# A change to a kernel

A Trainium2 kernel in Tile. Each change is traced through the code before it is run; then its result is given, and at the end why.

## The inputs

From the reference program:

~~~python
D_MODEL = 1024
BATCH = 1
SEQ = 1024
DEPTH = 1
RET_HEADS = 4
RET_HEAD_DIM = 128
RET_WIDTH = RET_HEADS * RET_HEAD_DIM
RET_CHUNK = 128
ROPE_BASE = 10000.0
SGU_GROUPS = 4
SGU_GROUP_DIM = 128
SGU_WIDTH = SGU_GROUPS * SGU_GROUP_DIM
SGU_CHUNK = 128
MIX_WIDTH = RET_WIDTH + SGU_WIDTH
PROJ_WIDTH = 4 * RET_WIDTH + 2 * SGU_WIDTH
D_FF = 2816
CONV_WIDTH = 3
EPS = 1e-6
kernel_name = "hymba_style_retention_sgu_convffn"
_first_inputs = setup_inputs
_narrow_inputs = setup_inputs
_drawn_inputs = setup_inputs
def setup_inputs(seed: int = 0) -> dict:
    key = jax.random.key(seed)
    ks = jax.random.split(key, 16)
    f32 = jnp.float32
    nrm = lambda k, shape, scale: jax.random.normal(k, shape, f32) * scale
    return {
        "x": nrm(ks[0], (BATCH, SEQ, D_MODEL), 1.0),
        "mix_norm_g": 1.0 + nrm(ks[1], (DEPTH, D_MODEL), 0.01),
        "w_in": nrm(ks[2], (DEPTH, D_MODEL, PROJ_WIDTH), D_MODEL ** -0.5),
        "ret_norm_g": 1.0 + nrm(ks[3], (DEPTH, RET_WIDTH), 0.01),
        "sgu_ln_g": 1.0 + nrm(ks[4], (DEPTH, SGU_GROUPS, SGU_GROUP_DIM), 0.01),
        "sgu_ln_b": nrm(ks[5], (DEPTH, SGU_GROUPS, SGU_GROUP_DIM), 0.01),
        "sgu_w_s": nrm(ks[6], (DEPTH, SGU_GROUPS, SGU_CHUNK, SGU_CHUNK), SGU_CHUNK ** -0.5),
        "sgu_b_s": 1.0 + nrm(ks[7], (DEPTH, SGU_GROUPS, SGU_CHUNK), 0.01),
        "w_out": nrm(ks[8], (DEPTH, MIX_WIDTH, D_MODEL), MIX_WIDTH ** -0.5),
        "ffn_norm_g": 1.0 + nrm(ks[9], (DEPTH, D_MODEL), 0.01),
        "w_up": nrm(ks[10], (DEPTH, D_MODEL, 2 * D_FF), D_MODEL ** -0.5),
        "conv_w": nrm(ks[11], (DEPTH, CONV_WIDTH, 2 * D_FF), CONV_WIDTH ** -0.5),
        "conv_b": nrm(ks[12], (DEPTH, 2 * D_FF), 0.01),
        "w_down": nrm(ks[13], (DEPTH, D_FF, D_MODEL), D_FF ** -0.5),
        "final_norm_g": 1.0 + nrm(ks[14], (D_MODEL,), 0.01),
    }
def setup_inputs(seed=0):
    import zlib
    import numpy as np
    out = dict(_first_inputs(seed))
    spreads = {}
    factors = {'mix_norm_g': 5.241,
     'ret_norm_g': 8.0,
     'sgu_ln_g': 8.0,
     'sgu_ln_b': 8.0,
     'sgu_b_s': 8.0,
     'ffn_norm_g': 8.0,
     'conv_b': 8.0,
     'final_norm_g': 5.738}
    for name, (base, spread) in spreads.items():
        noise = np.random.default_rng([zlib.crc32(name.encode()), seed]).standard_normal(out[name].shape)
        drawn = base * np.exp(spread * noise) if base else spread * noise
        out[name] = __import__('jax').numpy.asarray(drawn.astype(out[name].dtype))
    for name, factor in factors.items():
        out[name] = (out[name] * factor).astype(out[name].dtype)
    return out
def setup_inputs(seed=0):
    out = dict(_narrow_inputs(seed))
    wider = {'ret_norm_g': 8.2,
     'sgu_ln_g': 11.4,
     'sgu_ln_b': 10.43,
     'sgu_b_s': 8.06,
     'ffn_norm_g': 5.55,
     'conv_b': 5.52,
     'final_norm_g': 6.42}
    for name, times in wider.items():
        mean = out[name].mean()
        out[name] = (mean + times * (out[name] - mean)).astype(out[name].dtype)
    return out
def setup_inputs(seed=0):
    import zlib
    import numpy as np
    out = dict(_drawn_inputs(seed))
    spreads = {}
    factors = {}
    for name, (base, spread) in spreads.items():
        noise = np.random.default_rng([zlib.crc32(name.encode()), seed]).standard_normal(out[name].shape)
        drawn = base * np.exp(spread * noise) if base else spread * noise
        out[name] = __import__('jax').numpy.asarray(drawn.astype(out[name].dtype))
    for name, factor in factors.items():
        out[name] = (out[name] * factor).astype(out[name].dtype)
    return out
~~~

## The kernel

This version passes the check below.

~~~python
import math
from contextlib import ExitStack
import numpy as np
import concourse.bass as bass
import concourse.tile as tile
from concourse import mybir
from concourse._compat import with_exitstack
F32 = mybir.dt.float32
F32R = mybir.dt.float32r
AF = mybir.ActivationFunctionType
ALU = mybir.AluOpType
P = 128
D = 1024
S = 1024
KT = D // P
NCH = S // P
NH = 4
NG = 4
FF = 2816
FT = FF // P
HALF = 512
EPS = 1e-6
PAIR = (P, 2, HALF)
KH = FT // 2
NB = 4 * KH
def host_constants():
    f = np.float32
    half = P // 2
    inv = np.power(10000.0, -np.arange(half) / half).astype(f)
    ang = (np.arange(S, dtype=f)[:, None] * inv[None, :]).astype(f)
    cos, sin = np.cos(ang).astype(f), np.sin(ang).astype(f)
    cosT = np.concatenate([cos.T, cos.T], 0)
    sinT = np.concatenate([sin.T, -sin.T], 0)
    lg = np.log(f(1.0) - np.power(f(2.0), f(-5.0) - np.arange(NH, dtype=f))).astype(f)
    pos = np.arange(P, dtype=f)
    diff = pos[None, :] - pos[:, None]
    scale = f(P ** -0.5)
    dm = np.where(diff[None] >= 0, np.exp(lg[:, None, None] * np.maximum(diff, f(0))[None]), f(0)).astype(f)
    maskT = (dm * scale).transpose(1, 0, 2)
    kdec = (np.exp(lg[:, None] * (f(P) - f(1) - pos)[None]).astype(f) * scale).T
    qdec = np.exp(lg[:, None] * (pos + f(1))[None]).astype(f)
    cdec = np.exp(lg * f(P)).astype(f)
    tri = (pos[:, None] <= pos[None, :]).astype(f)
    return {
        "mq": np.ascontiguousarray(np.stack([maskT, np.broadcast_to(qdec[None], (P, NH, P))], 2).astype(f)),
        "rope": np.ascontiguousarray(np.stack([cosT, sinT], 1).astype(f)),
        "kdec": np.ascontiguousarray(kdec.astype(f)),
        "tri": tri,
        "ident": np.eye(P, dtype=f),
        "cdec": [float(c) for c in cdec],
    }
HC = host_constants()
VEC = {"g1": (0, 8), "g2": (8, 8), "gf": (16, 8), "gr": (24, 4), "lng": (28, 4), "kdec": (32, 4), "cw": (36, 132), "cb": (168, 44)}
NVEC = 212
@with_exitstack
def decoder_layer(ctx, tc, io, out):
    nc = tc.nc
    cp = ctx.enter_context(tc.tile_pool(name="cp", bufs=1))
    up = ctx.enter_context(tc.tile_pool(name="up", bufs=38))
    hp = ctx.enter_context(tc.tile_pool(name="hp", bufs=4))
    wp = ctx.enter_context(tc.tile_pool(name="wp", bufs=3))
    sp = ctx.enter_context(tc.tile_pool(name="sp", bufs=2))
    pp = ctx.enter_context(tc.tile_pool(name="pp", bufs=4, space=bass.MemoryType.PSUM))
    dp = ctx.enter_context(tc.tile_pool(name="dp", bufs=1, space=bass.MemoryType.DRAM))
    def U(name, dt=F32, shape=(P, 1024)):
        return up.tile(list(shape), dt, tag="u", name=name)
    def H(name, shape=(P, 512)):
        return hp.tile(list(shape), F32, tag="h", name=name)
    def A(name):
        return pp.tile([P, HALF], F32, tag="acc", name=name, bufs=5)
    def M(name, shape=(P, 512)):
        return pp.tile(list(shape), F32, tag="sm", name=name, bufs=3)
    def W(name):
        return wp.tile([P, 8, P], F32, tag="w", name=name, bufs=4)
    vec = cp.tile([P, NVEC], F32, name="vec")
    ident = cp.tile([P, P], F32, name="ident")
    ones = cp.tile([P, P], F32, name="ones")
    tri = cp.tile([P, P], F32, name="tri")
    epst = cp.tile([P, 1], F32, name="epst")
    mhalf = cp.tile([P, 8], F32, name="mhalf")
    rc1 = cp.tile([P, 8], F32, name="rc1")
    def V(key, j=None):
        o, n = VEC[key]
        return vec[:, o:o + n] if j is None else vec[:, o + j:o + j + 1]
    hs = lambda t, h: t[:, h * HALF:(h + 1) * HALF]
    cut = lambda n: slice(n * P, (n + 1) * P)
    def split_w(src, name, tile=None, eng=None):
        n = src.shape[1]
        if tile:
            wh, wl = tile(name + "h"), tile(name + "l")
        else:
            wh = wp.tile([P, 8, P], F32R, tag="wh", name=name + "h")
            wl = wp.tile([P, 8, P], F32R, tag="wl", name=name + "l")
        nc.scalar.activation(wh[:, :n], src, AF.Copy)
        (eng or nc.vector).tensor_tensor(wl[:, :n], src, wh[:, :n].bitcast(F32), ALU.subtract)
        return wh, wl
    def split_dma(src, name):
        h, l = [wp.tile([P, 8, P], F32R, tag=f"w{x}", name=name + x) for x in "hl"]
        nc.gpsimd.dma_start(h, src)
        nc.scalar.activation(l, h.bitcast(F32), AF.Copy, scale=-1.0)
        nc.gpsimd.dma_start(l, src, accum_op=ALU.add)
        return h, l
    def load_w(src, name, n=KT, tile=None):
        w = W(name)
        nc.sync.dma_start(w[:, :n], src)
        return split_w(w[:, :n], name, tile)
    def split(src, name):
        h, l = U(name + "h", F32R, src.shape), U(name + "l", F32R, src.shape)
        nc.scalar.activation(h, src, AF.Copy)
        nc.vector.tensor_tensor(l, src, h.bitcast(F32), ALU.subtract)
        return h, l
    def mm(ps, w, r):
        wh, wl = w
        n = len(r)
        for k in range(n):
            rh, rl = r[k]
            for t, (a, b) in enumerate(((wh, rh), (wh, rl), (wl, rh))):
                a = a[k] if isinstance(a, list) else a[:, k]
                nc.tensor.matmul(ps, a, b, start=(k == 0 and t == 0), stop=(k == n - 1 and t == 2))
    def product(ps, w, r, start, part=None):
        wh, wl = w
        n = len(r)
        todo = [(wh, k, b) for k in range(n) for b in r[k]] + [(wl, k, r[k][0]) for k in range(n)]
        for i, (a, k, b) in list(enumerate(todo))[part or slice(None)]:
            nc.tensor.matmul(ps, a[:, k], b, start=(start and i == 0), stop=(i == 3 * n - 1), skip_group_check=not start)
    def UW(name):
        return U(name, F32, (P, 8, P))
    class Unit:
        def __init__(u, ws, R, name, tile=W, kh=4):
            u.wa, u.wb = ws
            u.kh = kh
            u.a = [u.wa[:, o:o + kh] for o in (0, kh)] if not isinstance(u.wa, list) else u.wa
            u.R, u.name, u.tile = R, name, tile
        def sub(u, o, a, b, op=ALU.subtract, eng=None):
            (eng or nc.vector).tensor_tensor(o, a, b, op)
        def prep(u, src, key, eng=None):
            h, l = split_w(src, u.name + key, eng=eng)
            return [(h[:, o:o + u.kh], l[:, o:o + u.kh]) for o in range(0, src.shape[1], u.kh)]
        def prep_a(u, eng=None):
            u.La = u.prep(u.wa, "a", eng)
        def sums_s(u, eng=None):
            k = u.kh
            u.s = s = u.tile(u.name + "s")[:, :2 * k]
            u.sub(s[:, :k], u.wb[:, :k], u.wb[:, k:], ALU.add, eng)
            u.sub(s[:, k:], s[:, :k], u.a[0], eng=eng)
        def split_s(u):
            u.Ls = u.prep(u.s, "b")
        def prep_s(u):
            u.sums_s()
            u.split_s()
        def sums_t(u, eng=None):
            k = u.kh
            u.t = t = u.tile(u.name + "t")[:, :2 * k]
            u.sub(t[:, k:], u.s[:, k:], u.a[1], eng=eng)
            u.sub(t[:, :k], u.a[0], u.wb[:, :k], eng=eng)
        def split_t(u):
            u.Lt = u.prep(u.t, "c")
        def prep_t(u):
            u.sums_t()
            u.split_t()
        def prep_b(u):
            u.Lb = u.prep(u.wb[:, u.kh:], "d")[0]
        def m1(u, bank=A):
            u.X = bank(u.name + "X")
            product(u.X, u.La[0], u.R["R11"], True)
        def n1(u):
            u.s1 = H(u.name + "p1")
            nc.scalar.activation(u.s1, u.X, AF.Copy)
        def m2(u):
            u.Z = A(u.name + "Z")
            product(u.Z, u.La[1], u.R["R21"], True)
        def n2(u):
            u.ra = U(u.name + "ra")
            u.sub(hs(u.ra, 0), u.Z, u.s1, ALU.add)
        def m5(u):
            u.Y = A(u.name + "Y")
            product(u.Y, u.Ls[0], u.R["T1"], True)
        def n5(u):
            u.s5 = H(u.name + "p5")
            nc.scalar.activation(u.s5, u.Y, AF.Copy, scale=-1.0)
        def m6(u):
            product(u.X, u.Ls[1], u.R["T2"], False)
        def n6(u):
            u.s6 = H(u.name + "p6")
            nc.scalar.activation(u.s6, u.X, AF.Copy)
        def m3(u):
            product(u.Y, u.Lt[1], u.R["R22"], False)
        def n3(u):
            u.sub(hs(u.ra, 1), u.s6, u.Y)
        def m7(u):
            product(u.X, u.Lt[0], u.R["T3"], False)
        def n7(u):
            u.rb = U(u.name + "rb")
            u.sub(hs(u.rb, 1), u.X, u.s5, ALU.add)
        def m4(u):
            product(u.X, u.Lb, u.R["T4"], False)
        def n4(u):
            nc.scalar.activation(hs(u.rb, 0), u.X, AF.Copy)
        def p(u, i, *k):
            getattr(u, f"m{i}")(*k)
            getattr(u, f"n{i}")()
    def load_pair(srcs, name, tile=W):
        ws = [tile(f"{name}w{j}")[:, :src.shape[1]] for j, src in enumerate(srcs)]
        for w, src in zip(ws, srcs):
            nc.sync.dma_start(w, src)
        return ws
    def finish(u):
        u.prep_s()
        u.p(5)
        u.p(6)
        u.prep_t()
        u.p(3)
        u.p(7)
        u.prep_b()
        u.p(4)
        return u.ra, u.rb
    def unit(srcs, R, name):
        u = Unit(load_pair(srcs, name), R, name)
        if name[0] == "u":
            h, l = split_dma(srcs[0], name + "a")
            u.La = [(h[:, o:o + 4], l[:, o:o + 4]) for o in (0, 4)]
        else:
            u.prep_a()
        u.p(1)
        u.p(2)
        return finish(u)
    def block(R, key, parts):
        R[key] = []
        for j, p in enumerate(parts):
            h, l = split(p, f"{key}{j}")
            R[key] += [(h[:, m], l[:, m]) for m in range(p.shape[1])]
    def sub2(eng, o, a, b):
        for j in range(2):
            eng.tensor_tensor(o[j], a[j], b[j], ALU.subtract)
    def both(us, *names):
        for n in names:
            for u in us:
                u.p(n) if isinstance(n, int) else getattr(u, n)()
    wk = [H(f"wk0{j}", (P, 4, P)) for j in range(2)]
    wq, wsv = W("wq0"), W("wsv0")
    wv, wg = UW("wv0"), UW("wg0")
    raw = [[U(f"x{half}{j}", F32, PAIR) for j in range(4)] for half in range(2)]
    r11, r21, r12, r22 = raw[0][:2], raw[0][2:], raw[1][:2], raw[1][2:]
    nc.vector.memset(ones, 1.0)
    nc.vector.memset(epst, EPS)
    nc.vector.memset(mhalf, -0.5)
    with tc.manual_schedule(engines={mybir.EngineType.SP}):
        def ldx(half, j):
            nc.sync.dma_start(raw[half][j], io["xT"][:, 2 * j:2 * j + 2, half * HALF:(half + 1) * HALF])
        nc.sync.dma_start(vec, io["vec"])
        nc.sync.dma_start(wk[0], io["w_in"][:, 4, :4])
        ldx(0, 0)
        ldx(0, 1)
        nc.sync.dma_start(wk[1], io["w_in"][:, 4, 4:])
        nc.sync.dma_start(wv, io["w_in"][:, 8])
        ldx(0, 2)
        ldx(0, 3)
        nc.sync.dma_start(wsv, io["w_in"][:, 20])
        ldx(1, 0)
        ldx(1, 1)
        nc.sync.dma_start(wq, io["w_in"][:, 0])
        ldx(1, 2)
        ldx(1, 3)
        nc.sync.dma_start(wg, io["w_in"][:, 12])
    R = {k: [] for k in ("R11", "R21", "T1", "T2", "R22", "T3", "T4")}
    def hi_lo(key, t, j=None):
        h, l = [U(f"{key}{len(R[key])}{i}", F32R, PAIR) for i in "hl"]
        if j is None:
            nc.scalar.activation(h, t, AF.Copy)
            nc.vector.tensor_tensor(l, t, h.bitcast(F32), ALU.subtract)
        else:
            for m in range(2):
                nc.scalar.activation(h[:, m], t[:, m], AF.Identity, scale=V("g1", 2 * j + m))
            for m in range(2):
                nc.vector.scalar_tensor_tensor(l[:, m], t[:, m], V("g1", 2 * j + m), h[:, m].bitcast(F32), ALU.mult, ALU.subtract)
        R[key] += [(h[:, m], l[:, m]) for m in range(2)]
    def gain(t, j):
        for m in range(2):
            nc.scalar.activation(t[:, m], t[:, m], AF.Identity, scale=V("g1", 2 * j + m))
    def combine(o, x, j, y, op=ALU.subtract):
        for m in range(2):
            nc.vector.scalar_tensor_tensor(o[:, m], x[:, m], V("g1", 2 * j + m), y[:, m], ALU.mult, op)
    a0, b0 = us = [Unit([wk, wq], R, "A0"), Unit([wv, wg], R, "B0", UW)]
    g0 = Unit([wsv, None], R, "G0")
    def split_a(u, j):
        h, l = split_w(u.a[j], f"{u.name}a{j}")
        u.La += [(h, l)]
    xn = []
    ss1 = sp.tile([P, 8], F32, tag="ss", name="ss1")
    def load_xn(a, b):
        for n in range(a, b):
            xn.append(U(f"xn{n}"))
            nc.sync.dma_start(xn[n], io["xN"][:, n])
    def squares(a, b):
        for n in range(a, b):
            nc.scalar.activation(xn[n], xn[n], AF.Square, accum_out=ss1[:, n:n + 1])
    with tc.manual_schedule(engines={mybir.EngineType.PE, mybir.EngineType.DVE, mybir.EngineType.Activation}):
        a0.La = []
        split_a(a0, 0)
        hi_lo("R11", r11[0], 0)
        hi_lo("R11", r11[1], 1)
        a0.m1()
        split_a(a0, 1)
        b0.prep_a()
        b0.m1()
        hi_lo("R21", r21[0], 2)
        a0.n1()
        hi_lo("R21", r21[1], 3)
        a0.m2()
        g0.prep_a()
        b0.n1()
        b0.m2()
        gain(r12[0], 0)
        combine(r11[0], r11[0], 0, r12[0])
        a0.n2()
        gain(r12[1], 1)
        g0.m1(M)
        hi_lo("T1", r11[0])
        combine(r11[1], r11[1], 1, r12[1])
        b0.n2()
        a0.sums_s()
        hi_lo("T1", r11[1])
        g0.n1()
        g0.m2()
        a0.split_s()
        a0.m5()
        b0.sums_s()
        g0.n2()
        load_xn(0, 3)
        b0.split_s()
        for j in range(2):
            combine(r11[j], r22[j], 2 + j, r11[j], ALU.add)
        a0.n5()
        b0.m5()
        for j in range(2):
            hi_lo("T2", r11[j])
        b0.n5()
        a0.m6()
        hi_lo("R22", r22[0], 2)
        a0.sums_t()
        hi_lo("R22", r22[1], 3)
        b0.m6()
        a0.split_t()
        b0.sums_t()
        b0.split_t()
        for j in range(2):
            combine(r12[j], r22[j], 2 + j, r12[j])
        a0.n6()
        b0.n6()
        a0.m3()
        b0.m3()
        hi_lo("T3", r12[0])
        hi_lo("T3", r12[1])
        a0.n3()
        a0.m7()
        for j in range(2):
            combine(r21[j], r21[j], 2 + j, r11[j])
        a0.prep_b()
        b0.n3()
        hi_lo("T4", r21[0])
        b0.m7()
        a0.n7()
        hi_lo("T4", r21[1])
        b0.prep_b()
        a0.m4()
        b0.n7()
        squares(0, 3)
        b0.m4()
        a0.n4()
        b0.n4()
    load_xn(3, NCH)
    rope = [U("cosR"), U("sinR")]
    nc.sync.dma_start(ident, io["ident"])
    for j in range(2):
        nc.sync.dma_start(rope[j], io["rope"][:, j])
    nc.sync.dma_start(tri, io["tri"])
    early = [(u.ra, u.rb) for u in us]
    def rstd_columns(ss, width, name):
        n = ss.shape[1]
        ms = sp.tile([P, 8], F32, tag="ms", name=name + "ms")
        nc.vector.tensor_scalar(ms[:, :n], ss, 1.0 / width, EPS, ALU.mult, ALU.add)
        rc = sp.tile([P, 8], F32, tag="rc", name=name + "rc")
        nc.gpsimd.tensor_tensor(rc[:, :n], ms[:, :n], mhalf[:, :n], ALU.pow)
        return rc
    squares(3, NCH)
    nc.vector.tensor_copy(rc1, rstd_columns(ss1, D, "r1"))
    rb1 = U("rb1")
    dg = U("dg", F32, (P, 8, P))
    nc.vector.tensor_tensor(dg, ident.unsqueeze(1).to_broadcast([P, 8, P]), rc1.unsqueeze(2).to_broadcast([P, 8, P]), ALU.mult)
    for half in range(2):
        ps = M(f"r1bc{half}")
        nc.tensor.matmul(ps, ones, dg[:, half * 4:(half + 1) * 4], start=True, stop=True)
        nc.scalar.activation(hs(rb1, half), ps, AF.Copy)
    for j in range(2):
        nc.vector.tensor_tensor(rope[j], rope[j], rb1, ALU.mult)
    mixd = dp.tile([P, 8, S], F32, name="mixd")
    chunks = lambda t: t.rearrange("p (n c) -> p n c", c=P)
    def rotate(t, b):
        nc.vector.tensor_tensor(b[0:64], t[64:128], rope[1][64:128], ALU.mult)
        nc.vector.tensor_tensor(b[64:128], t[0:64], rope[1][0:64], ALU.mult)
        nc.vector.tensor_tensor(t, t, rope[0], ALU.mult)
        nc.gpsimd.tensor_tensor(t, t, b, ALU.add)
    def small4(name, f, n=4):
        ps = M(name, (P, 4, P))
        for j in range(n):
            f(ps[:, j], j)
        return ps
    def mixed(half):
        cols = slice(half * HALF, (half + 1) * HALF)
        rows = [(0, 2), (4, 6), (2, 3), (6, 7)]
        ld = [U(f"mr{half}{a}", F32, (P, b - a, HALF)) for a, b in rows]
        for t, (a, b) in zip(ld, rows):
            nc.sync.dma_start(t, mixd[:, a:b, cols])
        res = []
        for t, (a, b) in zip(ld, rows):
            hi, lo = split(t, f"mx{half}{a}")
            res += [(hi[:, m], lo[:, m]) for m in range(b - a)]
        return res
    MIX = [0, 1, 4, 5, 2, 6, 3, 7]
    for h in range(NH):
        hc = sp.tile([P, 4, P], F32, tag="hc", name=f"hc{h}")
        nc.sync.dma_start(hc[:, 0:2], io["mq"][:, h])
        kT, qT = early[0] if h == 0 else unit([io["w_in"][:, 4 + h], io["w_in"][:, h]], R, f"A{h}")
        kn, sT = U(f"kn{h}", F32, (P, 8, P)), U(f"sT{h}", F32, (P, 8, P))
        rotate(kT, kn.rearrange("p a b -> p (a b)"))
        rotate(qT, sT.rearrange("p a b -> p (a b)"))
        for half in range(2):
            pk = small4(f"pk{h}{half}", lambda o, j: nc.tensor.transpose(o, kT[:, cut(half * 4 + j)], ident))
            nc.scalar.activation(kn[:, half * 4:half * 4 + 4], pk, AF.Identity, scale=V("kdec", h))
        for half in range(2):
            ps = small4(f"pS{h}{half}", lambda o, j: nc.tensor.matmul(o, kT[:, cut(half * 4 + j)], qT[:, cut(half * 4 + j)], start=True, stop=True))
            nc.vector.tensor_tensor(sT[:, half * 4:half * 4 + 4], ps, hc[:, 0].unsqueeze(1).to_broadcast([P, 4, P]), ALU.mult)
        qd = chunks(qT)
        nc.gpsimd.tensor_tensor(qd, qd, hc[:, 1].unsqueeze(1).to_broadcast([P, 8, P]), ALU.mult)
        vT, sg = early[1] if h == 0 else unit([io["w_in"][:, 8 + h], io["w_in"][:, 12 + h]], R, f"B{h}")
        v = chunks(vT)
        pv = [small4(f"pv{h}{half}", lambda o, j: nc.tensor.transpose(o, vT[:, cut(half * 4 + j)], ident)) for half in range(2)]
        for half in range(2):
            nc.vector.tensor_tensor(v[:, half * 4:half * 4 + 4], pv[half], rc1[:, half * 4:half * 4 + 4].unsqueeze(2).to_broadcast([P, 4, P]), ALU.mult)
        nc.vector.tensor_tensor(sg, sg, rb1, ALU.mult)
        nc.scalar.activation(sg, sg, AF.Silu)
        pkv = [small4(f"pkv{h}{half}", lambda o, j: nc.tensor.matmul(o, kn[:, half * 4 + j], v[:, half * 4 + j], start=True, stop=True), 4 - half) for half in range(2)]
        st = kn
        for n in range(NCH - 1):
            src = pkv[n // 4][:, n % 4]
            if n == 0:
                nc.vector.tensor_copy(st[:, 0], src)
            else:
                nc.vector.scalar_tensor_tensor(st[:, n], st[:, n - 1], HC["cdec"][h], src, ALU.mult, ALU.add)
        ss = sp.tile([P, 8], F32, tag="ss", name=f"oss{h}")
        def attend(n):
            def f(o, j):
                nc.tensor.matmul(o, sT[:, n + j], v[:, n + j], start=True, stop=(n + j == 0))
                if n + j:
                    nc.tensor.matmul(o, qd[:, n + j], st[:, n + j - 1], start=False, stop=True)
            return f
        pos = [small4(f"po{h}{half}", attend(half * 4)) for half in range(2)]
        for half, po in enumerate(pos):
            lo = half * 4
            on = sT[:, lo:lo + 4]
            for j in range(4):
                nc.scalar.activation(on[:, j], po[:, j], AF.Square, accum_out=ss[:, lo + j:lo + j + 1])
            rc = rstd_columns(ss[:, lo:lo + 4], P, f"o{h}{half}")
            nc.vector.tensor_tensor(on, po, rc[:, :4].unsqueeze(2).to_broadcast([P, 4, P]), ALU.mult)
            pt = small4(f"pt{h}{half}", lambda o, j: nc.tensor.transpose(o, on[:, j], ident))
            nc.vector.scalar_tensor_tensor(hs(sg, half), pt.rearrange("p a b -> p (a b)"), V("gr", h), hs(sg, half), ALU.mult, ALU.mult)
        if h < NH - 1:
            nc.sync.dma_start(mixd[:, h], sg)
        g = h
        ws, cb = hc[:, 2], hc[:, 3]
        nc.sync.dma_start(ws, io["wsT"][:, g])
        nc.gpsimd.tensor_tensor(ws, ws, tri, ALU.mult)
        lb = sp.tile([P, P], F32, tag="lb", name=f"lb{g}", bufs=1)
        nc.sync.dma_start(lb, io["lnb"][g].partition_broadcast(P))
        nc.sync.dma_start(cb, io["bs"][g].partition_broadcast(P))
        pc = M(f"pc{g}", (P, P))
        nc.tensor.matmul(pc, lb, ws, start=True, stop=True)
        nc.vector.tensor_tensor(cb, pc, cb, ALU.add)
        if g:
            svT, u = unit([io["w_in"][:, 20 + g], io["w_in"][:, 16 + g]], R, f"G{g}")
        else:
            g0.wb = W("G0w1")
            nc.sync.dma_start(g0.wb, io["w_in"][:, 16])
            svT, u = finish(g0)
        if g == NG - 1:
            mx = [mixed(0), None]
            direct = [split(sg, "mx3")]
        nc.vector.tensor_tensor(u, u, rb1, ALU.mult)
        nc.scalar.activation(u, u, AF.Gelu)
        sv = chunks(svT)
        pt = [small4(f"psv{g}{half}", lambda o, j: nc.tensor.transpose(o, svT[:, cut(half * 4 + j)], ident)) for half in range(2)]
        bst = sp.tile([P, 8, 6], F32, tag="bst", name=f"bst{g}")
        mv = sp.tile([P, 8, 2], F32, tag="mv", name=f"mv{g}")
        for n in range(NCH):
            nc.scalar.activation(sv[:, n], pt[n // 4][:, n % 4], AF.Gelu, scale=rc1[:, n:n + 1])
        for n in range(NCH):
            nc.vector.bn_stats(bst[:, n], sv[:, n])
            nc.vector.bn_aggr(mv[:, n], bst[:, n])
        rv = rstd_columns(mv[:, :, 1], 1.0, f"v{g}")
        for n in range(NCH):
            nc.vector.tensor_scalar(sv[:, n], sv[:, n], mv[:, n, 0:1], rv[:, n:n + 1], ALU.subtract, ALU.mult)
        if g == NG - 1:
            mx[1] = mixed(1)
        pm = [small4(f"pmx{g}{half}", lambda o, j: nc.tensor.matmul(o, sv[:, half * 4 + j], ws, start=True, stop=True)) for half in range(2)]
        for half in range(2):
            m = sv[:, half * 4:half * 4 + 4]
            nc.vector.scalar_tensor_tensor(m, pm[half], V("lng", g), cb.unsqueeze(1).to_broadcast([P, 4, P]), ALU.mult, ALU.add)
            (nc.gpsimd if g < NG - 1 else nc.vector).tensor_tensor(hs(u, half), hs(svT, half), hs(u, half), ALU.mult)
        if g < NG - 1:
            nc.sync.dma_start(mixd[:, 4 + g], u)
    class Norm:
        def __init__(u, parts, name):
            u.parts, u.name, u.n = parts, name, parts[0].shape[1]
        def columns(u):
            nb = u.n // P
            pc = M(u.name + "pc", (P, nb * len(u.parts)))
            for i, t in enumerate(u.parts):
                for j in range(nb):
                    nc.tensor.matmul(pc[:, i * nb + j:i * nb + j + 1], t[:, cut(j)], ones[:, :1], start=True, stop=True)
            rc = sp.tile([P, 8], F32, tag="rc", name=u.name + "rc")
            if len(u.parts) > 1:
                nc.vector.reduce_sum(rc[:, :nb], pc.rearrange("p (a b) -> p b a", b=nb), axis=mybir.AxisListType.X)
                pc = rc[:, :nb]
            nc.scalar.activation(rc[:, :nb], pc, AF.Sqrt, scale=1.0 / D, bias=epst)
            nc.vector.reciprocal(rc[:, :nb], rc[:, :nb])
            u.dg = H(u.name + "dg")[:, :u.n].rearrange("p (a b) -> p a b", b=P)
            nc.vector.tensor_tensor(u.dg, ident.unsqueeze(1).to_broadcast([P, nb, P]), rc[:, :nb].unsqueeze(2).to_broadcast([P, nb, P]), ALU.mult)
        def spread(u):
            u.rs = M(u.name)[:, :u.n]
            nc.tensor.matmul(u.rs, ones, u.dg, start=True, stop=True)
            return u.rs
    x2d = dp.tile([P, 8, S], F32, name="x2d")
    direct.append(split(u, "mx7"))
    for half in range(2):
        mx[half] += [tuple(hs(t, half) for t in d) for d in direct]
    R = {}
    sqs = [H(f"sq{th}") for th in range(2)]
    xr = [{}, {}]
    wo = {}
    KEEP = (0, 1, 4, 5, 6, 7)
    ORDER = [6, 7, 4, 5, 2, 3]
    Ur = lambda name: U(name, F32R, (P, 8, P))
    class Out:
        def __init__(u, th, n):
            u.th, u.n, u.cols = th, n, slice(th * HALF, (th + 1) * HALF)
            u.w = wo.pop(n) if n in wo else load_w(io["w_out"][:, n], f"wo{th}{n}", tile=Ur if th == 0 and n in KEEP[2:] else None)
            if th == 0 and n in KEEP:
                wo[n] = u.w
            if n % 2 == 0:
                t = U(f"xr{th}{n}", F32, PAIR)
                nc.sync.dma_start(t, io["xT"][:, n:n + 2, u.cols])
                xr[th][n // 2] = t
        def product(u):
            u.ps = A(f"po{u.th}{u.n}")
            mm(u.ps, [[t[:, k] for k in MIX] for t in u.w], mx[u.th])
        def residual(u):
            u.y = xr[u.th][u.n // 2][:, u.n % 2]
            nc.vector.tensor_tensor(u.y, u.ps, u.y, ALU.add)
            if u.n % 2:
                nc.sync.dma_start(x2d[:, u.n - 1:u.n + 1, u.cols], xr[u.th][u.n // 2])
        def square(u):
            u.sq = sqs[u.th] if u.n == 0 else H(f"xq{u.th}{u.n}")
            nc.scalar.activation(u.sq, u.y, AF.Square)
        def add(u):
            if u.n:
                nc.vector.tensor_tensor(sqs[u.th], sqs[u.th], u.sq, ALU.add)
        def all(u):
            for f in (u.product, u.residual, u.square, u.add):
                f()
    def prescaled(th):
        return [U(f"nx{th}{j}", F32, PAIR) for j in range(4)]
    def prescale(nx, th, n):
        nc.scalar.activation(nx[n // 2][:, n % 2], xr[th][n // 2][:, n % 2], AF.Identity, scale=V("g2", n))
    def scale(eng, t, rs):
        eng.tensor_tensor(t, t, rs.unsqueeze(1).to_broadcast(list(PAIR)), ALU.mult)
    for th, n in [(0, 0), (0, 1), (1, 0), (1, 1)]:
        Out(th, n).all()
    for n in range(2, 8):
        Out(0, n).all()
    nx0 = prescaled(0)
    for n in range(8):
        prescale(nx0, 0, n)
    with tc.manual_schedule(engines={mybir.EngineType.PE}):
        Out(1, ORDER[0]).all()
        nr = Norm([sqs[0]], "r20")
        nr.columns()
        Out(1, ORDER[1]).all()
        rs = nr.spread()
    for t in nx0:
        scale(nc.vector, t, rs)
    r11, r21 = nx0[:2], nx0[2:]
    block(R, "R11", r11)
    block(R, "R21", r21)
    for n in ORDER[2:3]:
        Out(1, n).all()
    us = u0, u1 = [Unit(load_pair([io["w_up"][:, i], io["w_up"][:, FT + i]], f"u{i}", UW), R, f"u{i}", UW) for i in range(2)]
    for u in us:
        h, l = split(u.wa, u.name + "a")
        u.La = [(h[:, o:o + 4], l[:, o:o + 4]) for o in (0, 4)]
    outs = [Out(1, n) for n in ORDER[3:]]
    for o in outs[:-2]:
        o.all()
    u2 = Unit(load_pair([io["w_up"][:, 2], io["w_up"][:, FT + 2]], "u2"), R, "u2")
    u2.prep_a()
    nx1 = prescaled(1)
    for n in [0, 1] + ORDER[:-2]:
        prescale(nx1, 1, n)
    r12, r22 = nx1[:2], nx1[2:]
    o1, o2 = outs[-2:]
    def sub(o, a, b):
        nc.vector.tensor_tensor(o, a, b, ALU.subtract)
    def block_of(key, parts):
        R[key] = []
        for j, t in enumerate(parts):
            h, l = split(t, f"{key}{j}")
            R[key] += [(h[:, m], l[:, m]) for m in range(2)]
    with tc.manual_schedule(engines={mybir.EngineType.PE, mybir.EngineType.DVE, mybir.EngineType.Activation}):
        o1.product()
        o1.residual()
        o1.square()
        prescale(nx1, 1, o1.n)
        o1.add()
        u0.prep_s()
        o2.product()
        o2.residual()
        o2.square()
        prescale(nx1, 1, o2.n)
        u1.sums_s()
        u0.X = A("u0X")
        product(u0.X, u0.La[0], R["R11"], True)
        nr = Norm([sqs[1], o2.sq], "r21")
        nr.columns()
        u0.Z = A("u0Z")
        product(u0.Z, u0.La[1], R["R21"], True, slice(0, 6))
        rs = nr.spread()
        product(u0.Z, u0.La[1], R["R21"], True, slice(6, 12))
        u1.split_s()
        u0.n1()
        for j in range(2):
            scale(nc.vector, r12[j], rs)
            sub(r11[j], r11[j], r12[j])
        u0.n2()
        u1.p(1)
        block_of("T1", r11)
        u1.p(2)
        for j in range(2):
            scale(nc.vector, r22[j], rs)
            nc.vector.tensor_tensor(r11[j], r22[j], r11[j], ALU.add)
        u2.p(1, M)
        u2.m2()
        block_of("T2", r11)
        u2.n2()
        u0.sums_t()
        u0.split_t()
        u0.p(5)
        block_of("R22", r22)
        u1.p(5)
        u1.sums_t()
        for j in range(2):
            sub(r12[j], r22[j], r12[j])
        u0.p(6)
        u1.split_t()
        u1.p(6)
        block_of("T3", r12)
        u0.p(3)
        sub2(nc.vector, r21, r21, r11)
        u1.p(3)
        block_of("T4", r21)
        u0.p(7)
        u1.p(7)
        both(us, "prep_b", 4)
    early = [(u.ra, u.rb) for u in us]
    BLK = {k: i for i, k in enumerate(("R11", "R21", "R22", "T1", "T3", "T4", "T2"))}
    gbs = [dp.tile([P, 7, n, HALF], F32, name=f"gb{n}") for n in (KH - 1, 1)]
    halves = lambda t: t.rearrange("p (a b) -> p a b", b=HALF)
    class Taps:
        def __init__(u, r, i):
            u.r, u.i = r, i
        def last(u):
            u.t = U(f"cv{u.i}")
            nc.scalar.activation(u.t, u.r, AF.Identity, scale=V("cw", 88 + u.i), bias=V("cb", u.i))
        def tap(u, d):
            nc.vector.scalar_tensor_tensor(u.t[:, d:], u.r[:, :S - d], V("cw", 88 - 44 * d + u.i), u.t[:, d:], ALU.mult, ALU.add)
        def all(u):
            u.last()
            u.tap(1)
            u.tap(2)
            return u.t
    def silu(t):
        nc.scalar.activation(t, t, AF.Silu)
    def gate(i, a, b, eng=None):
        (eng or nc.vector).tensor_tensor(a, a, b, ALU.mult)
        g[i] = halves(a)
    g = {}
    def conv(ra, rb, i):
        a = Taps(ra, i).all()
        silu(a)
        gate(i, a, Taps(rb, FT + i).all())
    def blocks_of(j):
        e, o = g.pop(2 * j), g.pop(2 * j + 1)
        gb, j = gbs[j // (KH - 1)], j % (KH - 1)
        nc.gpsimd.dma_start(gb[:, 0, j], e[:, 0])
        nc.gpsimd.dma_start(gb[:, 1:3, j], o)
        for x, y, z in ((e[:, 0], e[:, 1], e[:, 0]), (e[:, 1], o[:, 1], e[:, 1]), (o[:, 1], o[:, 1], e[:, 0]), (o[:, 0], o[:, 0], o[:, 1])):
            nc.gpsimd.tensor_tensor(x, y, z, ALU.subtract)
        nc.gpsimd.dma_start(gb[:, 3:5, j], e)
        nc.gpsimd.dma_start(gb[:, 5:7, j], o)
    class Up(Unit):
        def __init__(u, i):
            u.i = i
            super().__init__(load_pair([io["w_up"][:, j] for j in (i, FT + i)], f"u{i}"), R, f"u{i}")
            u.prep_a()
    KEY = {1: "R11", 2: "R21", 5: "T1", 6: "T2", 7: "T3", 4: "T4", 3: "R22"}
    SEQ = [2, 1, 5, 6, 3, 7, 4]
    wd = io["w_down"]
    a1, a2, b1, b2 = [wd[:, i, j] for i in range(2) for j in range(2)]
    SRC = {1: [a1], 2: [a2], 4: [b2], 5: [b1, b2], 6: [a1], 3: [a2], 7: [a1, b1]}
    sums = {}
    act = {i: [] for i in SEQ}
    wts = {i: [] for i in SEQ}
    def load_act(i, j):
        n = min(2, KH - 2 * j)
        src = gbs[0][:, BLK[KEY[i]], 2 * j:2 * j + 2] if n == 2 else gbs[1][:, BLK[KEY[i]]]
        if n == 2:
            h, l = [U(f"g{i}{j}{x}", F32R, PAIR) for x in "hl"]
        else:
            e = U(f"g{i}{j}e", F32R, PAIR)
            h, l = e[:, :1], e[:, 1:]
        x = l.bitcast(F32)
        (nc.gpsimd if i == SEQ[0] else nc.sync).dma_start(x, src)
        nc.scalar.activation(h, x, AF.Copy)
        nc.vector.tensor_tensor(l, x, h.bitcast(F32), ALU.subtract)
        act[i] += [(h[:, m], l[:, m]) for m in range(n)]
    def last_act(i, x):
        e = U(f"g{i}e", F32R, PAIR)
        nc.scalar.activation(e[:, 0], x, AF.Copy)
        nc.vector.tensor_tensor(e[:, 1], x, e[:, 0].bitcast(F32), ALU.subtract)
        act[i].append((e[:, 0], e[:, 1]))
    def load_wt(i, t):
        lo, n = 8 * t, min(8, NB - 8 * t)
        raw = []
        if i == 5:
            sums[t] = U(f"ds{t}", F32, (P, 8, P))
            raw.append(sums[t][:, :n])
        else:
            for m in range(len(SRC[i])):
                raw.append(W(f"wd{i}{t}{m}")[:, :n])
        for m, src in enumerate(SRC[i]):
            if i == 5 and m:
                nc.gpsimd.dma_start(raw[0], src[:, lo:lo + n], accum_op=ALU.add)
            else:
                nc.sync.dma_start(raw[m], src[:, lo:lo + n])
        w = raw[0]
        if i in (6, 3):
            s = sums[t][:, :n]
            x, y = {6: (s, w), 3: (w, s)}[i]
            nc.vector.tensor_tensor(s, x, y, ALU.subtract)
            w = s
        elif i == 7:
            nc.vector.tensor_tensor(w, w, raw[1], ALU.subtract)
        h, l = split_w(w, f"wd{i}{t}", tile=(lambda name: U(name, F32R, (P, 8, P))) if i == 2 and t % 2 == 0 or i == SEQ[-1] and t < 4 else None)
        wts[i] += [(h[:, m], l[:, m]) for m in range(n)]
    x2 = [None] * 8
    def load_x2(n):
        x2[n] = U(f"x2{n}")
        nc.sync.dma_start(x2[n], x2d[:, n])
    def down(ps, i, p, start, ks, stop, cols=slice(0, HALF)):
        first = start
        todo = [(k, s) for k in ks for s in range(2)] + [(k, 2) for k in ks]
        for n, (k, s) in enumerate(todo):
            w, r = wts[i][p * KH + k], act[i][k]
            nc.tensor.matmul(ps, w[s // 2], r[s % 2][:, cols], start=first, stop=stop and n == len(todo) - 1, skip_group_check=True)
            first = False
    def acc(n, half, ps):
        o = hs(x2[n], half)
        nc.vector.tensor_tensor(o, ps, o, ALU.add)
    PREP = {2: [(load_act, j) for j in range(5)]}
    for i in SEQ[1:]:
        PREP[i] = [(f, int(j)) for f, j in zip([load_act, load_act, load_wt] * 3 + [load_wt] * 3, "010231452345")]
        if i == 1:
            PREP[i] = [(load_act, j) for j in range(5)] + [(load_wt, j) for j in range(6)]
    def prep(i, n):
        for f, j in PREP[i][:n]:
            f(i, j)
        PREP[i] = PREP[i][n:]
    todo = [*early, finish(u2)]
    done = 0
    def conv_next():
        nonlocal done
        conv(*todo[done], done)
        if done % 2:
            blocks_of(done // 2)
        done += 1
    for i in range(3, FT - 2):
        todo.append(unit([io["w_up"][:, i], io["w_up"][:, FT + i]], R, f"u{i}"))
        while len(todo) - done > max(0, 3 - (i - 3) // 3):
            conv_next()
    while done < len(todo):
        conv_next()
    manual = ExitStack()
    manual.enter_context(tc.manual_schedule(engines={mybir.EngineType.PE}))
    us = [Up(i) for i in (FT - 2, FT - 1)]
    for u in us:
        u.tile = UW
        u.p(1)
    both(us, "sums_s", "split_s", 2, "sums_t")
    prep(2, 1)
    both(us, 5)
    prep(2, 1)
    both(us, "split_t", 6)
    prep(2, 1)
    both(us, 3)
    load_wt(2, 0)
    prep(2, 1)
    both(us, 7, "prep_b")
    prep(2, 1)
    load_wt(2, 1)
    both(us, 4)
    load_wt(2, 2)
    for i, u in enumerate(us):
        conv(u.ra, u.rb, FT - 2 + i)
        load_wt(2, 3 + i)
        prep(1, 1)
    load_wt(2, 5)
    prep(1, 3)
    load_x2(0)
    load_x2(2)
    e, o = g[FT - 2], g[FT - 1]
    last_act(2, o[:, 0])
    last1 = U("g1e", F32R, PAIR)
    nc.scalar.activation(last1[:, 0], e[:, 0], AF.Copy)
    nc.vector.tensor_tensor(last1[:, 1], e[:, 0], last1[:, 0].bitcast(F32), ALU.subtract)
    blocks_of(KH - 1)
    sq = U("sq3")
    class Block:
        def __init__(u, b0, nb):
            u.blk, u.nb, u.key, u.n, u.t = slice(b0, b0 + nb), nb, b0, 0, None
        def square(u, n, add=True):
            u.t = H(f"x3q{u.key}{n}")[:, :u.nb] if u.n else sq[:, u.blk]
            nc.scalar.activation(u.t, x2[n][:, u.blk], AF.Square)
            if add and u.n:
                nc.vector.tensor_tensor(sq[:, u.blk], sq[:, u.blk], u.t, ALU.add)
            u.n += 1
        def norm(u, last=False):
            u.nr = Norm([sq[:, u.blk]] + [u.t] * last, f"r3{u.key}")
            u.nr.columns()
        def store(u, n):
            y = x2[n][:, u.blk]
            nc.vector.scalar_tensor_tensor(y, y, V("gf", n), u.nr.rs, ALU.mult, ALU.mult)
            nc.sync.dma_start(out[:, n, u.blk], y)
    ba, bb, bc = Block(HALF, HALF), Block(0, 256), Block(256, 256)
    X = [None] * 4
    Z = [M(f"dZ{p}") for p in range(3)] + [A("dZ3")]
    for p in range(4):
        down(Z[p], 2, p, True, range(KH - 1), False)
        prep(1, 1)
    for p in range(4):
        down(Z[p], 2, p, False, [KH - 1], True)
        if p:
            load_x2(2 * p + 2) if p < 3 else None
        acc(2 * p, 0, Z[p])
    prep(1, 20)
    act[1].append((last1[:, 0], last1[:, 1]))
    for i, nxt in zip(SEQ[1:-1], SEQ[2:]):
        for p in range(4):
            prep(nxt, 3)
            if i in (1, 6, 7):
                if i == 1:
                    X[p] = A(f"dX{p}")
                ps = X[p]
            else:
                if i == 5:
                    load_x2(2 * p + 1)
                ps = M(f"dY{i}{p}")
            down(ps, i, p, i in (1, 5, 3), range(KH), True)
            for n, half in {1: [(0, 0)], 5: [(0, 1), (1, 1)], 6: [(0, 1)], 3: [(0, 1)], 7: [(1, 1)]}[i]:
                acc(2 * p + n, half, ps)
            if i == 7:
                for b in (ba, bb, bc):
                    b.square(2 * p)
    manual.close()
    with tc.manual_schedule(engines={mybir.EngineType.PE, mybir.EngineType.DVE, mybir.EngineType.Activation}):
        def squares(b, ns):
            return [lambda n=n: b.square(n) for n in ns]
        def stores(b, ns):
            return [lambda n=n: b.store(n) for n in ns]
        todo = [squares(ba, (1, 3)), squares(ba, (5, 7)), [ba.norm], [lambda: ba.nr.spread()] + stores(ba, range(2)),
                stores(ba, range(2, 6)), [bb.norm] + stores(ba, range(6, 8)), [lambda: bb.nr.spread()] + stores(bb, range(8)), []]
        for k in range(8):
            s, p = divmod(k, 4)
            b = (bb, bc)[s]
            ps = X[p][:, b.blk]
            down(ps, 4, p, False, range(KH), True, b.blk)
            y = x2[2 * p + 1][:, b.blk]
            nc.vector.tensor_tensor(y, ps, y, ALU.add)
            b.square(2 * p + 1, k < 7)
            for f in todo[k]:
                f()
        bc.norm(True)
        bc.nr.spread()
        for n in range(8):
            bc.store(n)
def kernel(**inputs):
    import concourse.bacc as bacc
    from concourse.bass_utils import run_bass_kernel_spmd
    a = {k: np.asarray(v) for k, v in inputs.items()}
    c = np.ascontiguousarray
    def cols(w, kt):
        j = w.shape[1] // P
        return c(w.reshape(kt, P, j, P).transpose(1, 2, 0, 3))
    def per_part(v):
        return v.reshape(-1, P).T
    x = a["x"][0]
    vec = np.concatenate([
        per_part(a["mix_norm_g"][0]), per_part(a["ffn_norm_g"][0]), per_part(a["final_norm_g"]),
        per_part(a["ret_norm_g"][0]), per_part(a["sgu_ln_g"][0]), HC["kdec"],
        per_part(a["conv_w"][0]), per_part(a["conv_b"][0])], axis=1)
    arrays = {
        "xT": c(x.T.reshape(KT, P, S).transpose(1, 0, 2)),
        "xN": c(x.reshape(NCH, P, D).transpose(1, 0, 2)),
        "w_in": cols(a["w_in"][0], KT),
        "w_out": cols(a["w_out"][0], KT),
        "w_up": cols(a["w_up"][0], KT),
        "w_down": c(cols(a["w_down"][0], FT).reshape(P, 4, 2, FT // 2, 2, P).transpose(0, 2, 4, 1, 3, 5).reshape(P, 2, 2, NB, P)),
        "vec": c(vec),
        "wsT": c(a["sgu_w_s"][0].transpose(2, 0, 1)),
        "lnb": c(a["sgu_ln_b"][0]),
        "bs": c(a["sgu_b_s"][0]),
        **{k: HC[k] for k in ("rope", "mq", "tri", "ident")},
    }
    nc = bacc.Bacc("TRN2", target_bir_lowering=False, num_devices=1)
    io = {k: nc.dram_tensor(f"in_{k}", v.shape, F32, kind="ExternalInput").ap() for k, v in arrays.items()}
    out = nc.dram_tensor("out_0", (P, KT, S), F32, kind="ExternalOutput").ap()
    with tile.TileContext(nc, schedule_with_timeline_sim=True) as tc:
        decoder_layer(tc, io, out)
    r = run_bass_kernel_spmd(nc, [{f"in_{k}": v for k, v in arrays.items()}], core_ids=[0])
    o = r.results[0]["out_0"]
    return c(o.transpose(2, 1, 0).reshape(1, S, D))
~~~

## The check

Each version is built for the chip and then run in the instruction-level simulator with its race detector on. The run must end, and the outputs must be finite and agree with the reference within bounds. A version can fail by a data race, a semaphore race, a deadlock, NaN or inf, wrong values, a read of memory that it has not written, or a refusal by the build. The simulator fills memory that was never written with NaN and refuses most reads of bytes that still belong to an earlier tile. Tile gives a tile its slot at its first write; tiles of one tag take their slots in the order in which the code first writes them, while other ready work may be reordered; a deadlock over slots is found when the kernel is built.

## Change 1, to the kernel above

~~~diff
--- before.py
+++ after.py
@@ -281,7 +281,8 @@
         for m in range(2):
             nc.vector.scalar_tensor_tensor(o[:, m], x[:, m], V("g1", 2 * j + m), y[:, m], ALU.mult, op)
     a0, b0 = us = [Unit([wk, wq], R, "A0"), Unit([wv, wg], R, "B0", UW)]
-    g0 = Unit([wsv, None], R, "G0")
+    g0 = Unit([wsv, W("G0w1")], R, "G0")
+    nc.sync.dma_start(g0.wb, io["w_in"][:, 16])
     def split_a(u, j):
         h, l = split_w(u.a[j], f"{u.name}a{j}")
         u.La += [(h, l)]
@@ -364,10 +365,20 @@
         b0.prep_b()
         a0.m4()
         b0.n7()
-        squares(0, 3)
+        g0.sums_s()
+        squares(0, 1)
+        g0.split_s()
         b0.m4()
         a0.n4()
+        squares(1, 2)
+        g0.sums_t()
+        g0.m5()
         b0.n4()
+        squares(2, 3)
+        g0.m6()
+        g0.n5()
+        g0.split_t()
+        g0.n6()
     load_xn(3, NCH)
     rope = [U("cosR"), U("sinR")]
     nc.sync.dma_start(ident, io["ident"])
@@ -479,9 +490,11 @@
         if g:
             svT, u = unit([io["w_in"][:, 20 + g], io["w_in"][:, 16 + g]], R, f"G{g}")
         else:
-            g0.wb = W("G0w1")
-            nc.sync.dma_start(g0.wb, io["w_in"][:, 16])
-            svT, u = finish(g0)
+            for i in (3, 7):
+                g0.p(i)
+            g0.prep_b()
+            g0.p(4)
+            svT, u = g0.ra, g0.rb
         if g == NG - 1:
             mx = [mixed(0), None]
             direct = [split(sg, "mx3")]
~~~

### Trace

1. The hunks in order.
 - Hunk 1: `g0 = Unit([wsv, W("G0w1")], R, "G0")` with `nc.sync.dma_start(g0.wb, io["w_in"][:, 16])`. A tile of tag "w" (pool `wp`, bufs=4, `[P, 8, P]` F32) is now first written before the manual PE/DVE/Activation block.
 - Hunk 2: at the end of that block, `g0.sums_s`, `split_s`, `sums_t`, `m5`, `m6`, `n5`, `split_t` and `n6` are added, and `squares(0, 3)` is cut into three. Tags touched: "w" (G0s, G0t), "wh"/"wl" (G0b, G0c), "acc" (G0Y), "h" (G0p5, G0p6), and the "sm" bank of g0.X.
 - Hunk 3: `finish(g0)` becomes `p(3)`, `p(7)`, `prep_b`, `p(4)`, and the late load of G0w1 goes away.

2. Operands of hunk 1. `W("G0w1")` is [128, 8, 128] and `io["w_in"][:, 16]` is [128, 8, 128], the same source as the removed lines. `Unit.__init__` only stores `u.wb`, and `u.a` comes from `wsv`. Shapes and names agree, and the DMA writes the tile before `g0.sums_s` reads it.

3. Tag "w" before the change, in first-write order. `wq0` and `wsv0` are loaded in the SP block. `b0` is a `UW` unit, so its s and t are U tiles. `a0` is built as `Unit([wk, wq], R, "A0")` with the default `tile=W`, so `sums_s` makes A0s and `sums_t` makes A0t. The `wk` tiles have tag "h". That gives wq0, wsv0, A0s, A0t: exactly four tiles for `bufs=4`. G0w1 came fifth, after the manual block, when a0 had finished with its tiles.

4. Tag "w" after the change. The first writes now run wq0, wsv0, G0w1, A0s, A0t, G0s, G0t. The G0w1 load stands in the code ahead of the manual block and waits on nothing computed there, so it takes the third slot. A0s takes the fourth, at `u.sub(s[:, :k], u.wb[:, :k], u.wb[:, k:], ALU.add, eng)`. Question: which slot can A0t have?

5. The first write of A0t is the first line of `a0.sums_t()`:
 `u.sub(t[:, k:], u.s[:, k:], u.a[1], eng=eng)`. The four holders at that moment are:
 - wq0 is `a0.wb`. It is read again by the second line of `sums_t` (`u.a[0], u.wb[:, :k]`) and by `a0.prep_b()` (`u.wb[:, u.kh:]`), both later than the first write of A0t.
 - wsv0 is `g0.wa`. It was read by `g0.prep_a()`, but `g0.sums_s` reads `u.a[0]`, and `g0.sums_t` reads `u.a[1]` and `u.a[0]`. Both stand after `b0.n7()`, far below `a0.sums_t()` in the DVE order.
 - G0w1 is `g0.wb`. It is read by `g0.sums_s`, by `g0.sums_t`, and at last by `g0.prep_b()` in head 0.
 - A0s is read by this very instruction as `u.s[:, k:]`, so its release follows it.
 No slot is free, and each release depends on an instruction at or after the one that needs the slot.

6. Could reordering avoid this? The block is under `tc.manual_schedule(engines={PE, DVE, Activation})`, and `sub` uses `nc.vector` when `eng` is None. The DVE instructions therefore keep code order: `a0.sums_t`, then `a0.prep_b`, then `g0.sums_s`. Even without that order, A0s cannot be released before an instruction that reads it, and wq0 is read by the second half of the same `sums_t`. Freeing wsv0 first would need `g0.sums_t`, which reads G0s, a "w" tile first written after A0t in tag order. Handing slots out in code order also keeps G0w1 ahead of A0s and A0t. The cycle stands on every schedule.

7. Could A0t avoid the tag? `u.tile` for a0 is changed nowhere: `u.tile = UW` is set only on the last two Up units. The slice `[:, :2 * k]` with k=4 is the full tile. The allocation is `wp.tile(..., tag="w", bufs=4)`. The cycle is not escaped here.

8. The remaining added tiles, briefly, as if A0t had a slot.
 - "wh"/"wl" (bufs=3): with A0d and B0d live, G0b takes the slot of B0c, whose reader `b0.m7` stands earlier in PE order. G0c takes that of A0d after `a0.m4`, also earlier. In head 0, G0d can follow `g0.m5`, the reader of G0b's first half, and `g0.m6`, the reader of its second. This closes.
 - "h" (bufs=4): after `g0.sums_s` the wk tiles are free, as their last read was in `a0.sums_t`. G0p6 and G0p5 last until `g0.p(3)` and `g0.p(7)`, and no `H(...)` call stands between. This closes.

9. PSUM. `g0.m1(M)` put g0.X in an "sm" bank, and that bank was already held into head 0. `g0.m6` accumulates there after `n1` read it, and `n6` copies it before `m7` adds more, the same X sequence as in `finish`. G0Y in "acc" now stays live from `g0.m5` until `n3` in head 0. In between, `unit` is not called for h = 0, so no other A bank is claimed. `g0.m5` writes Y, `n5` reads it, and `m3` then accumulates into it, which keeps the arithmetic of `finish`.

10. Operands of the moved products. T1 and T2 are complete before `a0.m5` and `a0.m6`, and the R lists are not rebuilt until the FFN part. `squares` in three pieces writes the same `ss1` columns 0 to 2. No value fault appears.

11. Weighing. The early G0w1 turns four concurrent "w" tiles into five: at A0t's first write, wq0, wsv0, G0w1 and A0s are all unreleased, and each still has a reader at or behind that write. That is a slot cycle, certain on every schedule and met when the kernel is built, so nothing later can be reached. The forecast is a deadlock over slots.

Verdict before the run: it deadlocks (chance of passing: 3 in 100).

### Result

The version deadlocked.

~~~text
DeadlockException: Deadlock detected!
Tile lb1_1182 (needed by I-1183, InstDMACopy from kernel.py::485) is waiting for a slot of tag 'lb' of pool 'sp' (bufs=1); all of that tag's slots are held by lb0_699.
Tile hc2_1378 (needed by I-1379, InstDMACopy from kernel.py::433) is waiting for a slot of tag 'hc' of pool 'sp' (bufs=2); all of that tag's slots are held by hc0_581, hc1_814.
Tile A0t_348 (needed by I-349, InstTensorTensor from kernel.py::135) is waiting for a slot of tag 'w' of pool 'wp' (bufs=4); all of that tag's slots are held by A0s_247, G0w1_117, wq0_84, wsv0_85.
If the tiles on a line above must be live at the same time, raise bufs= for their tag or give some of them another tag.
  line 947, in kernel: with tile.TileContext(nc, schedule_with_timeline_sim=True) as tc:
~~~

## Trying a fix

Steps 4 and 5 found this: the message's `A0t_348` waits for tag 'w' (bufs=4), held by `A0s_247`, `G0w1_117`, `wq0_84` and `wsv0_85`. The lb and hc lines are likely downstream. The early G0w1 load is the fault; it must follow `a0.sums_t()`.

~~~diff
--- before.py
+++ after.py
@@ -282,6 +282,5 @@
             nc.vector.scalar_tensor_tensor(o[:, m], x[:, m], V("g1", 2 * j + m), y[:, m], ALU.mult, op)
     a0, b0 = us = [Unit([wk, wq], R, "A0"), Unit([wv, wg], R, "B0", UW)]
-    g0 = Unit([wsv, W("G0w1")], R, "G0")
-    nc.sync.dma_start(g0.wb, io["w_in"][:, 16])
+    g0 = Unit([wsv, None], R, "G0")
     def split_a(u, j):
         h, l = split_w(u.a[j], f"{u.name}a{j}")
@@ -340,4 +339,6 @@
         hi_lo("R22", r22[0], 2)
         a0.sums_t()
+        g0.wb = W("G0w1")
+        nc.sync.dma_start(g0.wb, io["w_in"][:, 16])
         hi_lo("R22", r22[1], 3)
         b0.m6()
~~~

A0t takes the fourth slot of tag "w". G0w1 follows in A0s's slot, free after `a0.split_s` and `a0.sums_t`; G0s and G0t can use those of wq0 and A0t, both done before `g0.sums_s`. No space is added. The risk is a second cycle among the moved steps, but "wh", "wl", "h", "acc" and "sm" recount within their buffers, so a pass is likely. Chance of passing: 87 in 100.

The patched version passed the check.

The run confirms that with G0w1 placed after A0t the build ends and the check passes; the patched version was not run on a chip. The patch cures the fault for the check. It gives up loading G0w1 before the manual block and keeps every added g0 step. "it must follow `a0.sums_t()`" holds only while G0w1 shares the four slots.

## Why change 1 failed

The rule, in part stated under "The check", is that a tile gets its slot at its first write, tiles of one tag in the order in which the code writes them, and keeps it until its own last use is done. Before the change, G0w1 was first written in head 0, after the manual block, when a0 had finished with its tiles. The four slots then sufficed for A0s and A0t.

On a chip. The build stops while the instructions are being ordered, so no program exists and nothing reaches a chip.

The trace in hindsight. The forecast was right, by the true cause. Step 5 decided it, and step 6 rules out a reordering. Step 4 says "The first writes now run wq0, wsv0"; the SP block loads `wsv` before `wq`, so wsv0 comes first. Step 3's list "wq0, wsv0, A0s, A0t", given as first-write order, has the same swap. Neither changes the count of five tiles for four slots. The patched version, which keeps the added g0 calls, bears out steps 8 to 10 on tags 'wh', 'wl' and 'h', the PSUM banks and the values, as far as the check goes.

To carry over. When a tile's first write is moved earlier, list its tag's tiles by first write. At each first write of that tag from there on, check that a slot is free or that some holder's last use can finish without waiting for this write, be it by its data, by slots and their order within a tag, or by any manual engine order, counting the writing instruction's own operands as still held.
